# A change to a kernel

A Trainium2 kernel in Tile. Each change is traced through the code before it is run; then its result is given, and at the end why.

## The inputs

From the reference program:

~~~python
D_MODEL = 1024
BATCH = 1
SEQ = 256
DEPTH = 2
CHUNK = 64
Q_BLOCK = 128
LN_EPS = 1e-5
DEEPNORM_ALPHA = (2 * DEPTH) ** 0.25
DEEPNORM_BETA = (8 * DEPTH) ** -0.25
D_FF = 2816
FFN_RES = 0.5
H_A = 8
HD_A = 64
ROT_A = HD_A // 4
ROPE_THETA = 500000.0
A_W = H_A * 2 * HD_A
H_B = 16
P_B = 64
D_INNER = H_B * P_B
G_B = 2
N_B = 128
CONV_B = 4
CONV_DIM = D_INNER + 2 * G_B * N_B
H_C = 16
HD_C = 64
C_W = H_C * HD_C
N_BRANCH = 3
BR_W = 1024
_SEGMENTS = (A_W, A_W, A_W, D_INNER, CONV_DIM, H_B, C_W, C_W, C_W, N_BRANCH * D_MODEL)
SPLIT_POINTS = tuple(int(v) for v in np.cumsum(_SEGMENTS)[:-1])
N_IN = int(sum(_SEGMENTS))
DEPTH_2 = 1
D_MIX = D_MODEL
HEAD_DIM = 64
GDN_HEADS = (D_MIX // 2) // HEAD_DIM
GDN_WIDTH = GDN_HEADS * HEAD_DIM
CONV_K = 4
SWA_Q_HEADS = (D_MIX // 2) // HEAD_DIM
SWA_KV_HEADS = 2
SWA_GROUP = SWA_Q_HEADS // SWA_KV_HEADS
SWA_Q_WIDTH = SWA_Q_HEADS * HEAD_DIM
SWA_KV_WIDTH = SWA_KV_HEADS * HEAD_DIM
WINDOW = 128
BLOCK = 128
N_GROUPS = 4
def setup_inputs(seed=0):
    out = dict(first_inputs(seed))
    for name, value in second_inputs(seed + 1).items():
        if name != "x":
            out[name + "_2"] = value
    return out
def setup_inputs(seed=0):
    import zlib
    import numpy as np
    out = dict(_drawn_inputs(seed))
    spreads = {}
    factors = {'gate_bias': 8.0,
     'diff_lambda': 3.077,
     'diff_subln_g': 8.0,
     'ssm_conv_b': 7.289,
     'ssm_D': 8.0,
     'ssm_norm_g': 8.0,
     'b_ada_2': 4.749,
     'gdn_out_norm_2': 3.968,
     'q_norm_2': 8.0,
     'k_norm_2': 8.0,
     'sinks_2': 64.0,
     'b_group_2': 24.557,
     'b_router_2': 27.769}
    for name, (base, spread) in spreads.items():
        noise = np.random.default_rng([zlib.crc32(name.encode()), seed]).standard_normal(out[name].shape)
        drawn = base * np.exp(spread * noise) if base else spread * noise
        out[name] = jnp.asarray(drawn.astype(out[name].dtype))
    for name, factor in factors.items():
        out[name] = (out[name] * factor).astype(out[name].dtype)
    return out
~~~

## The kernel

This version passes the check below. Parts that the changes do not touch are left out, as marked.

~~~python
import math
from contextlib import ExitStack
import concourse.bass as bass
import concourse.tile as tile
from concourse import mybir
F32 = mybir.dt.float32
F32R = mybir.dt.float32r
BF16 = mybir.dt.bfloat16
I32 = mybir.dt.int32
AF = mybir.ActivationFunctionType
ALU = mybir.AluOpType
AX = mybir.AxisListType
PSUM = bass.MemoryType.PSUM
D = 1024
S = 256
NB = 2
KD = 8
# ... lines 18 to 36 left out
K_ID, K_U, K_SUF, K_NU, K_NONE, K_STR, K_CAU, K_CHK = (128 * i for i in range(8))
def constants():
    import numpy as np
    i = np.arange(128)
    a, b = i[:, None], i[None, :]
    chk = np.zeros((128, 128))
# ... lines 43 to 49 stand in the diff
    ], axis=1).astype(np.float32)
    inv = np.float32(500000.0) ** (-np.arange(8, dtype=np.float32) * np.float32(2.0) / np.float32(16))
    ang = np.arange(S, dtype=np.float32)[:, None] * inv[None, :]
    rope = np.concatenate([np.cos(ang), np.sin(ang)], axis=1).astype(np.float32)
    inv2 = np.float32(10000.0) ** (-np.arange(32, dtype=np.float32) / np.float32(32))
    row = np.concatenate([np.tile(np.concatenate([inv2, i]), (128, 1)), a], axis=1).astype(np.float32)
    return {"ctab": t, "rope": rope, "levels": np.concatenate(levels, axis=1).astype(np.float32),
            "crow": row}
class Net:
    def __init__(self, ctx, tc, I):
        self.tc, self.nc, self.I = tc, tc.nc, I
        nc = self.nc
        E = ctx.enter_context
        self.const = E(tc.tile_pool(name="const", bufs=1))
        self.raw_p = E(tc.tile_pool(name="raw_p", bufs=4))
        self.hi_p = E(tc.tile_pool(name="hi_p", bufs=5))
        self.lo_p = E(tc.tile_pool(name="lo_p", bufs=5))
        self.big = E(tc.tile_pool(name="big", bufs=14))
        self.route_p = E(tc.tile_pool(name="route_p", bufs=1))
        self.ln_p = E(tc.tile_pool(name="ln_p", bufs=1))
        self.small = E(tc.tile_pool(name="small", bufs=2))
        self.s2 = E(tc.tile_pool(name="s2", bufs=8))
        self.s1 = E(tc.tile_pool(name="s1", bufs=4))
        self.s0 = E(tc.tile_pool(name="s0", bufs=3))
        self.pj = E(tc.tile_pool(name="pj", bufs=3, space=PSUM))
        self.acc = E(tc.tile_pool(name="acc", bufs=5, space=PSUM))
        self.dram = E(tc.tile_pool(name="dram", bufs=1, space=bass.MemoryType.DRAM))
        self.items, self.active = [], []
    def setup(self):
        nc, I = self.nc, self.I
        T = self.const.tile([128, 3 * 128], F32, name="ctab")
        nc.sync.dma_start(T[:, 0:128], I["ctab"][:, 0:128])
        self.ident, self.U, self.SUF = (T[:, o:o + 128] for o in (K_ID, K_U, K_SUF))
# ... lines 83 to 87 left out
    def setup1(self):
        nc, I, T = self.nc, self.I, self.ctab
        nc.sync.dma_start(T[:, 128:384], I["ctab"][:, 128:384])
        T2 = self.t8([128, 1, 640], F32, "ctab2")[:, 0, :]
# ... lines 92 to 94 left out
        B = self.const.tile([128, 704], BF16, name="bmask")
# ... lines 96 to 108 left out
    def t8(self, shape, dt, name):
        t = self.big.tile([128, 2048], dt, name=name, tag="b8")
        n = shape[1] * shape[2]
        return t[:, :n].rearrange("p (a b) -> p a b", a=shape[1])
    def bank(self, shape, name="y", pj=False):
        t = self.pj.tile([128, 512], F32, name="ps", tag="ps") if pj else self.acc.tile([128, 512], F32, name=name, tag="y")
        n = 1
        for v in shape[1:]:
            n *= v
        t = t[:, :n]
        if len(shape) == 3:
            return t.rearrange("p (a b) -> p a b", a=shape[1])
        return t
    def sc(self, shape, dt, name, prv=False):
        n = 1
        for v in shape[1:]:
            n *= v
        if prv:
            t = self.s0.tile([128, 512], dt, name=name, tag="sp")
        elif n <= 256:
            t = self.s1.tile([128, 256], dt, name=name, tag="sh")
        else:
            t = self.s2.tile([128, 512], dt, name=name, tag="sc")
        t = t[:, :n]
        if len(shape) == 2:
            return t
        if len(shape) == 3:
            return t.rearrange("p (a b) -> p a b", a=shape[1])
        return t.rearrange("p (a b c) -> p a b c", a=shape[1], b=shape[2])
    def W(self, src, a, b, fn):
        self.items.append(("w", src, a, b, fn))
    def DO(self, fn):
        self.items.append(("do", fn))
    def GO(self, fn, name, n=1):
        self.items.append(("go", fn, name, n))
    def JOIN(self, *names):
        self.items.append(("join", names))
    def step(self, only=None):
        for c in list(self.active):
            if only is not None and c[2] not in only:
                continue
            for _ in range(c[1]):
                if next(c[0], self) is self:
                    self.active.remove(c)
                    break
    def execute(self, ahead=2):
        ws = [it for it in self.items if it[0] == "w"]
        loaded, nxt = [], 0
        for it in self.items:
            if it[0] == "do":
                it[1]()
            elif it[0] == "go":
# ... lines 161 to 167 stand in the diff
                    nxt += 1
                it[4](*loaded.pop(0))
                self.step()
        while self.active:
            self.step()
    def wload(self, src, a, b):
        n = a * b
        raw = self.raw_p.tile([128, 1024], F32, name="raw", tag="raw")
        rv = raw[:, :n].rearrange("p (a b) -> p a b", a=a)
        srcs = src if isinstance(src, list) else [(slice(0, b), src)]
# ... lines 178 to 181 left out
        self.split(hi[:, :n], lo[:, :n], raw[:, :n])
        return (hi[:, :n].rearrange("p (a b) -> p a b", a=a), lo[:, :n].rearrange("p (a b) -> p a b", a=a))
    def mm3(self, out, ah, al, bh, bl, start, stop):
        mm = self.nc.tensor.matmul
        mm(out, ah, bh, start=start, stop=False)
        mm(out, ah, bl, start=False, stop=False)
        mm(out, al, bh, start=False, stop=stop)
    def split(self, hi, lo, src):
        self.nc.scalar.copy(hi, src)
        self.nc.vector.tensor_tensor(lo, src, hi.bitcast(F32), op=ALU.subtract)
    def split_s(self, hi, lo, src, scale):
        self.nc.scalar.activation(hi, src, AF.Copy if isinstance(scale, float) else AF.Identity, scale=scale)
        self.nc.vector.scalar_tensor_tensor(lo, src, scale, hi.bitcast(F32), op0=ALU.mult, op1=ALU.subtract)
# ... lines 195 to 198 left out
    def transposes(self, src, n=4):
        pt = self.bank([128, n, 128])
        for k in range(n):
            self.nc.tensor.transpose(pt[:, k, :], src[:, k * 128:(k + 1) * 128], self.ident)
        return pt
    def mm_tok(self, ys, tb, ah, al, wh, wl, start, stop):
        mm = self.nc.tensor.matmul
        t = slice(tb * 128, tb * 128 + 128)
        for j, y in enumerate(ys):
            c = slice(j * 512, min(j * 512 + 512, wh.shape[1]))
            mm(y, ah[:, t], wh[:, c], start=start, stop=False)
            mm(y, ah[:, t], wl[:, c], start=False, stop=False)
        for j, y in enumerate(ys):
            c = slice(j * 512, min(j * 512 + 512, wh.shape[1]))
            mm(y, al[:, t], wh[:, c], start=False, stop=stop)
    def tok(self, xT, w, c0, fn, n=512, lead=False):
        kn = 1024 // n
        parts = KD // kn
        st = {}
        def one(j, wh, wl, tb):
            xh, xl = xT()
            for q in range(kn):
                k = kn * j + q
                self.mm_tok([st["ys"][tb]], tb, xh[:, k, :], xl[:, k, :], wh[:, q, :], wl[:, q, :], k == 0, k == KD - 1)
        def tile(j):
            def run(wh, wl):
                if j == 0:
                    st["ys"] = [self.pj.tile([128, 512], F32, name="ps", tag="ps")[:, 0:n] for _ in range(NB)]
                    st["w"] = []
                st["w"].append((wh, wl))
                if lead:
                    if j == parts - 1:
                        for tb in range(NB):
                            for i, wt in enumerate(st["w"]):
                                one(i, *wt, tb)
                else:
                    for tb in range(NB):
                        one(j, wh, wl, tb)
                if j == parts - 1:
                    fn(*st["ys"])
            return run
        for j in range(parts):
            self.W(w[:, kn * j:kn * j + kn, c0:c0 + n], kn, n, tile(j))
    def fm(self, xT, w, c0, fn):
        st = {}
        def tile(j):
            def run(wh, wl):
                xh, xl = xT()
                if j == 0:
                    st["a"] = (wh, wl)
                    return
                ps = self.pj.tile([128, 512], F32, name="ps", tag="ps").rearrange("p (a b) -> p a b", a=2)
                for q in range(2):
                    c = slice(q * 128, q * 128 + 128)
                    for k in range(KD):
                        h, l = st["a"] if k < 4 else (wh, wl)
                        self.mm3(ps[:, q, :], h[:, k % 4, c], l[:, k % 4, c], xh[:, k, :], xl[:, k, :], k == 0, k == KD - 1)
                fn(ps)
            return run
        for j in range(2):
            self.W(w[:, 4 * j:4 * j + 4, c0:c0 + 256], 4, 256, tile(j))
    def narrow(self, xT, w, c0, fn):
        nc = self.nc
        def post(y):
            yield
            pd = self.bank([128, 2, 16])
            for tb in range(NB):
                nc.tensor.transpose(pd[:, tb, :], y[0:16, tb * 128:tb * 128 + 128], self.ident[0:16, 0:16])
            yield from fn(pd)
        def run(wh, wl):
            xh, xl = xT()
            ps = self.pj.tile([128, 512], F32, name="ps", tag="ps")[0:16, 0:S]
            for k in range(KD):
                self.mm3(ps, wh[:, k, :], wl[:, k, :], xh[:, k, :], xl[:, k, :], k == 0, k == KD - 1)
            y = self.sc([128, S], F32, "nar")
# ... lines 274 to 290 stand in the diff
                        one(k, (wh, wl), tb)
                    return
                st["w"].append((wh, wl))
                if k == kt - 1:
                    for tb in range(NB):
                        for i, wt in enumerate(st["w"]):
                            one(kt - last + i, wt, tb)
# ... lines 298 to 304 stand in the diff
        def pre():
            t = self.t8([128, 2, D], F32, "lngb")
            for i, src in enumerate((g, b)):
                nc.sync.dma_start(t[:, i, :], src.rearrange("(o n) -> o n", o=1).broadcast_to([128, D]))
            st["gb"] = t
            st["x"] = self.t8([128, NB, D], F32, "x")
            if mod:
                st["m"] = self.modrows(0, 1, "gain1")
                st["h"] = self.t8([128, NB, D], F32, "h1")
        def fn(tb, ys):
            x = S_["x"][:, tb, :]
            sb = self.small.tile([128, 2, 6], F32, name="st", tag="st")
            for n in range(2):
                c = slice(n * 512, n * 512 + 512)
# ... lines 319 to 324 left out
            for n in range(2):
                c = slice(n * 512, n * 512 + 512)
                nc.vector.scalar_tensor_tensor(x[:, c], x[:, c], mv[:, 0:1], st["gb"][:, 0, c], op0=ALU.subtract, op1=ALU.mult)
# ... lines 328 to 334 left out
        return pre, fn
    def to_T(self, S_, x):
        xh = self.t8([128, KD, S], F32R, "xh")
        xl = self.t8([128, KD, S], F32R, "xl")
        for tb in range(NB):
            for j in range(2):
                pt = self.transposes(x[:, tb, j * 512:(j + 1) * 512])
                o = (slice(None), slice(4 * j, 4 * j + 4), slice(tb * 128, tb * 128 + 128))
                self.split(xh[o], xl[o], pt)
        S_["xT"] = (xh, xl)
    def ffn(self, S_, w_in, w_out, g, b, mod=False):
# ... lines 346 to 350 left out
        def h_tile(kk):
            if kk % 8 == 0:
                H[kk // 8] = (self.t8([128, KD, S], F32R, "hh"), self.t8([128, KD, S], F32R, "hl"))
            h, l = H[kk // 8]
            return h[:, kk % 8, :], l[:, kk % 8, :]
        def lead():
            st = {"w": []}
            def tile(j):
                def run(wh, wl):
                    st["w"].append((wh, wl))
                    if j < 3:
                        return
                    hs = []
                    for tb in range(NB):
                        t = slice(tb * 128, tb * 128 + 128)
                        xh, xl = xT()
                        ps = self.pj.tile([128, 512], F32, name="ps", tag="ps")
                        for s in range(2):
                            for k in range(KD):
                                h, l = st["w"][2 * s + k // 4]
                                self.mm3(ps[:, s * 256:(s + 1) * 256], xh[:, k, t], xl[:, k, t], h[:, k % 4, :], l[:, k % 4, :],
                                         k == 0, k == KD - 1)
                        sg = self.sc([128, 256], F32, "sg", True)
                        nc.scalar.activation(sg, ps[:, 0:256], AF.Silu)
                        nc.vector.scalar_tensor_tensor(sg, sg, 0.5, ps[:, 256:512], op0=ALU.mult, op1=ALU.mult)
                        hs.append(sg)
                    o = [h_tile(0), h_tile(1)]
                    def post():
                        for tb in range(NB):
                            t = slice(tb * 128, tb * 128 + 128)
                            pt = self.transposes(hs[tb], 2)
                            self.split(H[0][0][:, 0:2, t], H[0][1][:, 0:2, t], pt)
                        yield
                    self.active.append((post(), 1, "post"))
                return run
            for j in range(4):
                c0 = (j // 2) * D_FF
                self.W(win[:, 4 * (j % 2):4 * (j % 2) + 4, c0:c0 + 256], 4, 256, tile(j))
        def pair(f):
            st = {}
            def gate(ps):
                st["sg"] = sg = self.sc([128, 2, S], F32, "sg", True)
                nc.scalar.activation(sg, ps, AF.Silu)
            def up(ps):
# ... lines 395 to 400 left out
                self.split(h[:, k:k + 2, :], l[:, k:k + 2, :], sg)
# ... lines 402 to 406 left out
        pre, fn = self.finisher(S_, g, b, mod)
        self.outp(lambda k: (H[k // 8][0][:, k % 8, :], H[k // 8][1][:, k % 8, :]), wout, KF, fn, pre=pre)
    def columns(self, l, L):
        nc, I = self.nc, self.I
# ... lines 411 to 422 left out
        V = self.ln_p.tile([128, 3, 16], F32, name="ssmv", tag="ssmv")
# ... lines 424 to 428 left out
        C = self.ln_p.tile([128, 128], F32, name="cols", tag="cols")
# ... lines 430 to 441 left out
        nc.vector.tensor_reduce(ld, lp, axis=AX.X, op=ALU.add)
# ... lines 443 to 449 left out
    def mixer(self, S_, l, L):
        nc, I = self.nc, self.I
# ... lines 452 to 458 left out
        def values(name, n):
            def fn(*ps):
# ... lines 461 to 484 left out
        def zgate(n):
            def fn(*ps):
# ... lines 487 to 498 left out
        def gate(r):
# ... lines 500 to 502 left out
            def fn(ps, j):
# ... lines 504 to 508 left out
        def branch(r, o, i):
            wb = I["w_branch"][l, r].rearrange("(k p) n -> p k n", p=128)
            def fn(ps, j):
# ... lines 512 to 533 left out
        wo = I["w_mix_out"][l].rearrange("(k p) n -> p k n", p=128)
        pre, fn = self.finisher(S_, I["ln2_g"][l], I["ln2_b"][l])
# ... lines 536 to 619 left out
    def pipe(self, n, stages, rest, ready=None):
        for t in range(n + len(stages) - 1):
            while ready is not None and not ready(t):
                yield
            for i in reversed(range(len(stages))):
                if 0 <= t - i < n:
                    stages[i](t - i)
            for _ in range(rest):
                yield
    def softplus(self, out, x, n):
# ... lines 630 to 632 left out
        ts, tt = nc.vector.tensor_scalar, nc.vector.tensor_tensor
# ... lines 634 to 637 left out
        tt(s, e, a, op=ALU.mult)
        tt(s2, s, s, op=ALU.mult)
# ... lines 640 to 643 left out
        tt(a, a, s, op=ALU.mult)
        nc.vector.scalar_tensor_tensor(out, x, 0.0, a, op0=ALU.max, op1=ALU.add)
    def steps(self, L, pd):
        nc = self.nc
        V = L["V"]
# ... lines 649 to 664 left out
    def conv(self, L, j, ps):
# ... lines 666 to 676 left out
        dst = L["X"][f // 8][:, f % 8:f % 8 + 2, :]
        nc.scalar.activation(dst, a, AF.Tanh, scale=0.5)
        nc.vector.scalar_tensor_tensor(dst, dst, 1.0, a, op0=ALU.add, op1=ALU.mult)
    def mamba(self, L):
        nc = self.nc
        X, V, dt, dA, eb, zs = (L[k] for k in ("X", "V", "dt", "dA", "eb", "zs"))
# ... lines 683 to 698 left out
        P = {}
# ... lines 700 to 711 left out
        def s2(h):
# ... lines 713 to 715 left out
            py, e = P["y"], P.pop(("e", h))
# ... lines 717 to 752 left out
    def stick(self, L):
        nc = self.nc
        nu, none = self.NU[:, 0:128], self.NU[:, 128:129].to_broadcast([128, 128])
        P = {}
        flat = lambda a: a.rearrange("p a b -> p (a b)")
        def s1(t):
            qT, kT = L["qc"], L["kc"]
            p = slice(64 * (t % 2), 64 * (t % 2) + 64)
            A, B = self.bank([128, 2, S]), self.bank([128, 2, 128])
# ... lines 762 to 785 left out
        def s2(t):
# ... lines 787 to 791 left out
            A = self.bank([128, 2, S])
# ... lines 793 to 818 left out
    def setup2(self):
        nc, I = self.nc, self.I
# ... lines 821 to 832 left out
        V = self.const.tile([128, 192], F32, name="vec2")
# ... lines 834 to 842 left out
        nc.tensor.transpose(ps, R, self.ident)
        C = self.const.tile([128, 128], F32, name="cols2")
        nc.vector.tensor_copy(C, ps)
        nc.scalar.activation(C[:, 112:120], C[:, 112:120], AF.Silu)
        nc.vector.tensor_scalar(C[:, 120:121], C[:, 120:121], 0.5, None, op0=ALU.mult)
        self.c2 = C
# ... lines 849 to 852 left out
    def rope2(self, tabs):
        nc, I = self.nc, self.I
        P = self.sc([128, 2], I32, "pos")
# ... lines 856 to 878 left out
        for g in ("q_norm_2", "k_norm_2"):
            T = tabs[:, len(self.rot), :, :, :]
            gv = self.v2[g].rearrange("p (a b) -> p a b", a=2)
            for tb in range(NB):
                for i, x in enumerate((c, s)):
                    nc.vector.tensor_tensor(T[:, tb, i, :].rearrange("p (a b) -> p a b", a=2), gv,
                                            x[:, tb:tb + 1, :].to_broadcast([128, 2, 32]), op=ALU.mult)
            self.rot[g] = T
    def modulation(self):
        nc, I = self.nc, self.I
        w = I["w_ada_2"][0].rearrange("(k p) n -> p k n", p=128)
        M = self.const.tile([128, 48], F32, name="mod")
        for s in range(6):
            acc = self.t8([128, 1, 1024], F32, "macc")[:, 0, :]
            for k in range(KD):
                raw = self.raw_p.tile([128, 1024], F32, name="raw", tag="raw")
                nc.sync.dma_start(raw, w[:, k, s * 1024:(s + 1) * 1024])
                yield
                c = self.c2[:, 112 + k:113 + k]
                if k == 0:
                    nc.vector.tensor_scalar(acc, raw, c, None, op0=ALU.mult)
                else:
                    nc.vector.scalar_tensor_tensor(acc, raw, c, acc, op0=ALU.mult, op1=ALU.add)
# ... lines 902 to 905 left out
            nc.vector.tensor_tensor(M[:, 8 * s:8 * s + 8], pm, self.c2[:, 8 * s:8 * s + 8], op=ALU.add)
        for i, s in ((0, 1), (1, 4)):
            nc.vector.scalar_tensor_tensor(M[:, 8 * s:8 * s + 8], M[:, 8 * s:8 * s + 8], 1.0,
                                           self.c2[:, 48 + 8 * i:56 + 8 * i], op0=ALU.add, op1=ALU.mult)
        yield
        pt = self.bank([128, 128])
        nc.tensor.transpose(pt[0:48, :], M, self.ident)
# ... lines 913 to 916 left out
    def modrows(self, s0, s1, name):
        t = self.t8([128, 2, D], F32, name)
        for i, s in enumerate((s0, s1)):
            row = self.mod[8 * s:8 * s + 8, :].rearrange("(o f) p -> o (f p)", o=1)
            self.nc.sync.dma_start(t[:, i, :], row.broadcast_to([128, D]))
        return t
    def modnorm(self, x, G, out):
# ... lines 924 to 929 left out
        self.rsqrt(ss[:, 0:1], ss[:, 0:1], 1.0 / D, EPS2)
        for n in range(2):
            c = slice(n * 512, n * 512 + 512)
# ... lines 933 to 935 left out
    def block2(self, S_, us):
        nc, I = self.nc, self.I
        w = I["w_in_2"][0].rearrange("(k p) n -> p k n", p=128)
        xT = lambda: S_["xT"]
        B = {"done": set()}
        self.B = B
        def alloc():
            B["X"] = (self.t8([128, 8, S], F32, "gqk"), self.t8([128, 4, S], F32, "gv"))
            t = self.big.tile([128, 2048], F32, name="sqkv", tag="b8")
            B["QV"] = t[:, 0:1536].rearrange("p (t n) -> p t n", t=2)
# ... lines 946 to 955 stand in the diff
                nc.scalar.copy(B["QV"][:, tb, 0:512].rearrange("p (j a d) -> p a j d", a=2, j=4),
                               ps[tb].rearrange("p (a j d) -> p a j d", a=2, j=4))
        def kv_out(*ps):
            for tb in range(NB):
                nc.scalar.copy(B["QV"][:, tb, 512:768], ps[tb])
# ... lines 961 to 968 left out
        self.narrow(xT, w, 2048, lambda pd: self.gates(B, pd))
        for j in (2, 3, 0, 1, 4, 5):
            self.fm(xT, w, j * 256, lambda ps, j=j: self.conv2(B, j, ps))
            if j == 3:
                self.GO(lambda: self.gdn(B), name="gdn")
# ... lines 974 to 984 stand in the diff
        for q in range(2):
            f = 2 * j + q
            cw = lambda i: self.c2[:, 64 + i * 12 + f:65 + i * 12 + f]
            nc.scalar.activation(a[:, q, :], ps[:, q, :], AF.Copy, scale=cw(3))
            for d in range(1, 4):
                nc.vector.scalar_tensor_tensor(a[:, q, d:], ps[:, q, 0:S - d], cw(3 - d), a[:, q, d:],
                                               op0=ALU.mult, op1=ALU.add)
        f = 2 * j
        dst = B["X"][f // 8][:, f % 8:f % 8 + 2, :]
        nc.scalar.activation(dst, a, AF.Tanh, scale=0.5)
        nc.vector.scalar_tensor_tensor(dst, dst, 1.0, a, op0=ALU.add, op1=ALU.mult)
        B["done"].add(j)
    def gates(self, B, pd):
# ... lines 998 to 1000 left out
        nc.vector.tensor_tensor(g, pd[:, :, 0:8], self.v2["dt_bias_2"].rearrange("p (o h) -> p o h", o=1).to_broadcast([128, 2, 8]), op=ALU.add)
# ... lines 1002 to 1007 left out
        nc.vector.tensor_tensor(g, g, self.v2["a_log_2"].rearrange("p (o h) -> p o h", o=1).to_broadcast([128, 2, 8]), op=ALU.mult)
# ... lines 1009 to 1021 left out
        while not all(n in B["done"] for n in names):
            yield
    def gdn(self, B):
        nc = self.nc
        X = B["X"]
        heads = lambda a: a.rearrange("p (h d) -> p h d", h=8)
        wide = lambda a, n=8: a.rearrange("p (h o) -> p h o", o=1).to_broadcast([128, n, 64])
        qk = self.t8([128, NB, 1024], F32, "gqkt")
        vk = self.t8([128, 4, 512], F32, "gvk")
        vb, kb = vk[:, 0:2, :], vk[:, 2:4, :]
        T = [self.t8([128, 8, S], F32, "gqkT"), self.t8([128, 4, S], F32, "gkbT")]
        qT, kT, kbT = T[0][:, 0:4, :], T[0][:, 4:8, :], T[1]
        def back(tb, j, src):
            pt = self.transposes(src)
            nc.scalar.copy(T[j // 2][:, 4 * (j % 2):4 * (j % 2) + 4, tb * 128:tb * 128 + 128], pt)
        for j in (1, 0, 2):
            yield from self.need(B, "gates", 2 * j, 2 * j + 1)
            for tb in range(NB):
                t = slice(tb * 128, tb * 128 + 128)
                pt = self.bank([128, 4, 128])
                for k in range(4):
                    f = 4 * j + k
                    nc.tensor.transpose(pt[:, k, :], X[f // 8][:, f % 8, t], self.ident)
# ... lines 1045 to 1047 left out
                else:
# ... lines 1049 to 1051 left out
                    nc.vector.tensor_reduce(ss, heads(sq), axis=AX.X, op=ALU.add)
# ... lines 1053 to 1056 left out
                    if j == 1:
                        nc.vector.tensor_tensor(heads(kb[:, tb, :]), o, wide(B["beta"][:, tb, :]), op=ALU.mult)
                yield
            if j < 2:
                for tb in range(NB):
                    back(tb, j, qk[:, tb, j * 512:(j + 1) * 512])
                    if j == 1:
# ... lines 1064 to 1070 stand in the diff
        for tb in range(NB):
            t = slice(tb * 128, tb * 128 + 128)
            for b in range(2):
                m0 = tb * 8 + b * 4
                p = slice(64 * b, 64 * b + 64)
                pl = self.bank([128, 4, 128])
                for i in range(4):
                    h = 2 * i + b
                    nc.tensor.matmul(pl[:, i, :], g[:, tb, h:h + 1].to_broadcast([128, 128]), self.U, start=True, stop=False)
# ... lines 1080 to 1084 left out
                    nc.tensor.matmul(pq[:, i, :], kT[p, i, t], qT[p, i, t], start=True, stop=True)
                for i in range(4):
                    h = 2 * i + b
                    nc.scalar.activation(AT[:, m0 + i, :], pl[:, i, :], AF.Exp, bias=nG[:, tb, h:h + 1])
                nc.vector.tensor_tensor(MT[:, m0:m0 + 4, :], AT[:, m0:m0 + 4, :], pk, op=ALU.mult)
                nc.vector.tensor_tensor(AT[:, m0:m0 + 4, :], AT[:, m0:m0 + 4, :], pq, op=ALU.mult)
# ... lines 1091 to 1096 stand in the diff
            nc.tensor.matmul(pu[:, h, :], Xt[:, m, :], vb[:, 0, h * 64:(h + 1) * 64], start=True, stop=True)
        v0 = self.sc([128, 512], F32, "v0")
        nc.scalar.copy(v0, pu.rearrange("p a b -> p (a b)"))
        yield
        pS = self.bank([128, 4, 64])
        for h in range(8):
            c = slice(h * 64, (h + 1) * 64)
            nc.tensor.matmul(pS[64 * (h % 2):64 * (h % 2) + 64, h // 2, :], kd[:, c], v0[:, c], start=True, stop=True)
        S1 = self.sc([128, 4, 64], F32, "S1")
        nc.scalar.copy(S1, pS)
        zs, O = B["zO"][:, 0:2, :], B["zO"][:, 2:4, :]
        yield from self.need(B, "z")
        def attn(tb, vv):
# ... lines 1110 to 1114 left out
            if tb == 0:
                nc.scalar.copy(O[:, 0, :], pf)
# ... lines 1117 to 1120 left out
            nc.scalar.activation(sq, O[:, tb, :], AF.Square)
            ss = self.small.tile([128, 8], F32, name="ss8", tag="ss8")
            nc.vector.tensor_reduce(ss, heads(sq), axis=AX.X, op=ALU.add)
            self.rsqrt(ss, ss, 1.0 / HD, EPS2)
            nc.vector.tensor_tensor(ov, ov, wide(ss), op=ALU.mult)
            nc.vector.tensor_tensor(O[:, tb, :], O[:, tb, :], zs[:, tb, :], op=ALU.mult)
# ... lines 1127 to 1134 stand in the diff
        for b in range(2):
            p = slice(64 * b, 64 * b + 64)
            pk = self.bank([128, 4, 64])
            pq = self.bank([128, 4, 64])
            for i in range(4):
                nc.tensor.matmul(pk[:, i, :], kbT[p, i, 128:256], S1[p, i, :], start=True, stop=True)
                nc.tensor.matmul(pq[:, i, :], qT[p, i, 128:256], S1[p, i, :], start=True, stop=True)
            e = eG[:, 0, :].rearrange("p (i b o) -> p i b o", b=2, o=1)[:, :, b, :].to_broadcast([128, 4, 64])
# ... lines 1143 to 1145 left out
        nc.vector.tensor_tensor(r1, vb[:, 1, :], r1, op=ALU.subtract)
# ... lines 1147 to 1149 left out
        for h in range(8):
            m = 8 + (h % 2) * 4 + h // 2
            nc.tensor.matmul(pu[:, h, :], Xt[:, m, :], r1[:, h * 64:(h + 1) * 64], start=True, stop=True)
        v1 = self.sc([128, 512], F32, "v1")
        nc.scalar.copy(v1, pu.rearrange("p a b -> p (a b)"))
        yield
        attn(1, v1)
        yield
# ... lines 1158 to 1215 stand in the diff
        heads = lambda a: a.rearrange("p (h d) -> p h d", h=n)
        tab = self.rot[gain][:, tb, :, :]
        sq = self.sc([128, w], F32, "sq2")
        nc.scalar.activation(sq, src, AF.Square)
        ss = self.small.tile([128, 8], F32, name="ss8b", tag="ss8b")[:, 0:n]
        nc.vector.tensor_reduce(ss, heads(sq), axis=AX.X, op=ALU.add)
        self.rsqrt(ss, ss, 1.0 / HD, EPS2)
        nc.vector.tensor_tensor(heads(src), heads(src), ss.rearrange("p (h o) -> p h o", o=1).to_broadcast([128, n, 64]), op=ALU.mult)
        c, s = (tab[:, i, :].rearrange("p (o d) -> p o d", o=1).to_broadcast([128, n, 64]) for i in range(2))
# ... lines 1225 to 1228 left out
        nc.vector.tensor_tensor(d4[:, :, 0, :], d4[:, :, 0, :], s4[:, :, 1, :], op=ALU.subtract)
        nc.vector.tensor_tensor(d4[:, :, 1, :], d4[:, :, 1, :], s4[:, :, 0, :], op=ALU.add)
    def swa(self, B):
        nc = self.nc
        QV = B["QV"]
        V = QV[:, :, 640:768]
        bank = lambda shape: self.bank(shape, pj=True)
        T = self.t8([128, 5, S], F32, "sqkT")
# ... lines 1237 to 1244 left out
        for tb in range(NB):
            t = slice(tb * 128, tb * 128 + 128)
            pt = bank([128, 4, 128])
            for j in range(4):
                nc.tensor.transpose(pt[:, j, :], QV[:, tb, j * 128:(j + 1) * 128], self.ident)
            nc.scalar.copy(T[:, 0:4, t], pt)
            pt = bank([128, 128])
            nc.tensor.transpose(pt, QV[:, tb, 512:640], self.ident)
            nc.scalar.copy(T[:, 4, t], pt)
# ... lines 1254 to 1256 left out
        P = {}
        def s1(h):
            b, j = h // 4, h % 4
            p = slice(64 * b, 64 * b + 64)
# ... lines 1261 to 1265 left out
            nc.vector.tensor_reduce(mx[:, 0:1], x[:, 0:128], axis=AX.X, op=ALU.max)
            nc.vector.tensor_reduce(mx[:, 1:2], x[:, 128:384], axis=AX.X, op=ALU.max)
# ... lines 1268 to 1276 left out
        def s2(h):
            pr, mx = P[h]
            pt = bank([128, 3, 128])
            for i in range(3):
                nc.tensor.transpose(pt[:, i, :], pr[:, i * 128:(i + 1) * 128], self.ident)
            wT = self.sc([128, 3, 128], F32, "wT")
            nc.scalar.copy(wT, pt)
            P[h] = (wT, mx)
        def s3(h):
            wT, mx = P.pop(h)
            b = h // 4
            po = bank([128, 2, 64])
            vc = slice(b * 64, b * 64 + 64)
            nc.tensor.matmul(po[:, 0, :], wT[:, 0, :], V[:, 0, vc], start=True, stop=True)
            nc.tensor.matmul(po[:, 1, :], wT[:, 1, :], V[:, 0, vc], start=True, stop=False)
            nc.tensor.matmul(po[:, 1, :], wT[:, 2, :], V[:, 1, vc], start=False, stop=True)
            for tb in range(NB):
                nc.vector.tensor_scalar(O[:, tb, h * 64:(h + 1) * 64], po[:, tb, :], mx[:, 2 + tb:3 + tb], None, op0=ALU.mult)
        yield from self.pipe(8, (s1, s2, s3), 1)
        for tb in range(NB):
            pt = bank([128, 4, 128])
# ... lines 1298 to 1305 stand in the diff
        def pre():
            B["gt"] = self.modrows(2, 5, "gates")
            B["G"] = self.modrows(3, 4, "gain2")
            B["h"] = self.t8([128, NB, D], F32, "h2")
            wr = self.hi_p.tile([128, 1024], F32, name="hi", tag="hi")[:, 0:288].rearrange("p (k n) -> p k n", k=KD)
            nc.sync.dma_start(wr[:, :, 0:4], I["w_group_2"][0].rearrange("(p k) n -> p k n", k=KD))
            nc.sync.dma_start(wr[:, :, 4:36], I["w_router_2"][0].rearrange("(p k) n -> p k n", k=KD))
            B["wr"] = wr
        def fn(tb, ys):
            x = S_["x"][:, tb, :]
            for n in range(2):
                c = slice(n * 512, n * 512 + 512)
# ... lines 1318 to 1320 left out
            h = B["h"][:, tb, :].rearrange("p (k q) -> p q k", k=KD)
            v = lambda a: a.rearrange("p (q k) -> p q k", k=KD)
            self.modnorm(x, B["G"], lambda n, t, s: (h[:, 64 * n:64 * n + 64, :], v(t), v(s)))
        return pre, fn
    def expert_gu(self, e):
        nc, I = self.nc, self.I
        ts = []
        for j in range(2):
            t = self.big.tile([128, 2048], F32, name="wgu", tag="b8").rearrange("p (k s n) -> p k s n", k=4, s=2)
            for s, nm in ((0, "w_gate_2"), (1, "w_up_2")):
                nc.sync.dma_start(t[:, :, s, :], I[nm][0, e].rearrange("(p k) n -> p k n", k=KD)[:, 4 * j:4 * j + 4, :])
            ts.append(t)
        return lambda k: [(slice(0, 512), ts[k // 4][:, k % 4, :, :].rearrange("p s n -> p (s n)"))]
    def expert_d(self, e):
        t = self.t8([128, 2, D], F32, "wd")
        self.nc.sync.dma_start(t, self.I["w_down_2"][0, e].rearrange("(p k) n -> p k n", k=2))
        return t
    def rows_of(self, nm, idx):
# ... lines 1339 to 1342 left out
        nc.gpsimd.indirect_dma_start(out=t, out_offset=None, in_=src, in_offset=bass.IndirectOffsetOnAxis(ap=idx, axis=0),
                                     bounds_check=32 * 128 - 1, oob_is_err=False)
        return t
    def extra_gu(self, idx):
        ts = [self.rows_of(nm, idx).rearrange("p (k n) -> p k n", k=KD) for nm in ("w_gate_2", "w_up_2")]
        return lambda k: [(slice(s * 256, s * 256 + 256), ts[s][:, k, :]) for s in range(2)]
    def extra_d(self, idx):
        return self.rows_of("w_down_2", idx).rearrange("p (k n) -> p k n", k=2)
    def route(self, B):
        nc, I = self.nc, self.I
        ts, tt, stt, red = nc.vector.tensor_scalar, nc.vector.tensor_tensor, nc.vector.scalar_tensor_tensor, nc.vector.tensor_reduce
        h = B["h"]
        hT = self.t8([128, KD, S], F32, "h2T")
        for tb in range(NB):
            for j in range(2):
                pt = self.transposes(h[:, tb, j * 512:(j + 1) * 512])
                o = hT[:, 4 * j:4 * j + 4, tb * 128:tb * 128 + 128]
                (nc.scalar.copy if j else nc.vector.tensor_copy)(o, pt)
        pr = self.bank([128, 2, 36])
        for tb in range(NB):
            for k in range(KD):
                nc.tensor.matmul(pr[:, tb, :], hT[:, k, tb * 128:tb * 128 + 128], B["wr"][:, k, :], start=k == 0, stop=k == KD - 1)
        B["t"] = []
        for tb in range(NB):
            th = self.raw_p.tile([128, 1024], F32R, name="raw", tag="raw")
            tl = self.raw_p.tile([128, 1024], F32R, name="raw", tag="raw")
            B["t"].append((th, tl))
        K = self.route_p
        R = self.t8([128, 2, 512], F32, "rt")
# ... lines 1372 to 1380 left out
        row = lambda a, n: a[:, 0:n].rearrange("p (o n) -> p o n", o=1).to_broadcast([128, 2, n])
        wide = lambda a, n: a.to_broadcast([128, 2, n])
        BIG = 64.0
        lg, el = new(4), new(32)
        tt(lg, pr[:, :, 0:4], row(self.v2["b_group_2"], 4), op=ALU.add)
        tt(el, pr[:, :, 4:36], row(self.v2["b_router_2"], 32), op=ALU.add)
        tmp, ix = new(8), new(1)
        def first_max(x, n, mx, out):
            red(mx, x, axis=AX.X, op=ALU.max)
            t = tmp[:, :, 0:n]
            tt(t, x, wide(mx, n), op=ALU.is_equal)
            ts(t, t, -BIG, BIG, op0=ALU.mult, op1=ALU.add)
            tt(t, t, row(self.iota, n), op=ALU.add)
            red(ix, t, axis=AX.X, op=ALU.min)
            tt(out, row(self.iota, n), wide(ix, n), op=ALU.is_equal)
        oh, m0, e4, pg = new(4), new(1), new(4), new(1)
        first_max(lg, 4, m0, oh)
        tt(e4, lg, wide(m0, 4), op=ALU.subtract)
        nc.scalar.activation(e4, e4, AF.Exp)
        red(pg, e4, axis=AX.X, op=ALU.add)
        g8, ig = new(4, 8), new(8)
        for tb in range(NB):
            tt(g8[:, tb, :, :], el[:, tb, :].rearrange("p (g e) -> p g e", g=4),
               oh[:, tb, :].rearrange("p (g o) -> p g o", o=1).to_broadcast([128, 4, 8]), op=ALU.mult)
            red(ig[:, tb, :], g8[:, tb, :, :].rearrange("p g e -> p e g"), axis=AX.X, op=ALU.add)
# ... lines 1406 to 1409 left out
        e2, c1, c2 = new(1), new(1), new(1)
        tt(e2, m2, m1, op=ALU.subtract)
# ... lines 1412 to 1414 left out
        tt(c2, c1, e2, op=ALU.mult)
        s1, s2, A = new(32), new(32), new(32)
# ... lines 1417 to 1422 left out
        tt(A, s1, s2, op=ALU.add)
# ... lines 1424 to 1490 left out
    def activate(self, u):
        nc = self.nc
        gu = u["gu"]
# ... lines 1494 to 1499 left out
        pt = self.bank([128, 4, 128])
# ... lines 1501 to 1575 left out
    def batch(self, B, b, us):
# ... lines 1577 to 1579 left out
        def places():
            P = pool.tile([128, 1024], F32R, name=tag, tag=tag).rearrange("p (t s) -> p t s", t=2)
# ... lines 1582 to 1591 left out
        def weights():
            P = st["P"]
# ... lines 1594 to 1604 left out
        def gather(k):
            P = st["P"]
# ... lines 1607 to 1615 left out
    def moe(self, S_, B, us, out):
# ... lines 1617 to 1631 left out
        todo = {}
# ... lines 1633 to 1696 left out
    def network(self, S_, out):
        I = self.I
# ... lines 1699 to 1718 left out
    def second(self, S_, out):
        us = [self.pair(j) for j in range(16)]
        self.block2(S_, us)
        self.DO(lambda: self.moe(S_, self.B, us, out))
def tile_kernel(ctx, tc, I, out):
    n = Net(ctx, tc, I)
    n.setup()
    S_ = {"x": n.t8([128, NB, D], F32, "x")}
# ... lines 1727 to 1748 left out
~~~

## The check

Each version is built for the chip and then run in the instruction-level simulator with its race detector on. The run must end, and the outputs must be finite and agree with the reference within bounds. A version can fail by a data race, a semaphore race, a deadlock, NaN or inf, wrong values, a read of memory that it has not written, or a refusal by the build. The simulator fills memory that was never written with NaN and refuses most reads of bytes that still belong to an earlier tile. Tile gives a tile its slot at its first write; tiles of one tag take their slots in the order in which the code first writes them, while other ready work may be reordered; a deadlock over slots is found when the kernel is built. The race detector takes semaphore waits and drains, with what follows from them, as order. Queue order serves between TensorE's matmuls and transposes, except in the row-tile case below; on another engine it does not order a compute instruction's write after an earlier compute instruction's read, whatever the distance. It also counts as data races, when nothing orders them, two engines on one PSUM bank and 32-partition quadrant, reads included; two matmuls from different row tiles of one tiling mode into one bank and quadrant; and two Pool instructions in which different Q7 cores both read or both write the same 16 partitions, the cores being counted from each operand's start partition. A wait on an engine's compute instruction covers its earlier compute instructions. Most reads of SBUF or PSUM bytes last written under another tensor's name are refused, padding included.

## Change 1, to the kernel above

~~~diff
--- before.py
+++ after.py
@@ -43,7 +43,7 @@
     chk[0, :64] = NEG
     up = np.where(b > a, NEG, 0.0)
     strict = np.where(a >= b, NEG, 0.0)
-    levels = [((a >> l) + 1 == (b >> l)) & ((b >> l) % 2 == 1) for l in range(7)]
+    levels = [((a >> l) + 1 == (b >> l)) & ((b >> l) % 2 == 1) for l in range(4, 7)] + [a // 16 % 2 == np.arange(2)[None, :]]
     t = np.concatenate([
         a == b, a <= b, a > b, -1.0 * (a > b), -np.ones((128, 128)),
         strict, np.where(a > b, NEG, 0.0), chk, up, strict, up,
@@ -161,7 +161,7 @@
                 self.active.append((it[1](), it[3], it[2]))
             elif it[0] == "join":
                 while any(c[2] in it[1] for c in self.active):
-                    self.step(it[1])
+                    self.step()
             else:
                 while nxt < len(ws) and len(loaded) <= ahead:
                     loaded.append(self.wload(*ws[nxt][1:4]))
@@ -274,17 +274,18 @@
             nc.scalar.copy(y[0:16, :], ps)
             self.active.append((post(y), 1, "narrow"))
         self.W(w[:, :, c0:c0 + 16], KD, 16, run)
-    def outp(self, aT, w, kt, fn, last=4, pre=None):
+    def outp(self, aT, w, kt, fn, last=4, pre=None, order=None, join={}, pre_at=None):
         st = {}
+        order = order or range(kt)
         def one(k, wt, tb):
-            ah, al = aT(k)
+            ah, al = aT(order[k])
             self.mm_tok(st["ys"][tb], tb, ah, al, wt[0][:, 0, :], wt[1][:, 0, :], k == 0, k == kt - 1)
         def tile(k):
             def run(wh, wl):
                 if k == 0:
                     st["ys"] = [[self.bank([128, 512]) for _ in range(2)] for _ in range(NB)]
                     st["w"] = []
-                if k == max(kt - 10, 0) and pre is not None:
+                if k == (max(kt - 10, 0) if pre_at is None else pre_at) and pre is not None:
                     pre()
                 if k < kt - last:
                     for tb in range(NB):
@@ -298,7 +299,9 @@
                         fn(tb, st["ys"][tb])
             return run
         for k in range(kt):
-            self.W(w[:, k:k + 1, :], 1, D, tile(k))
+            if k in join:
+                self.JOIN(join[k])
+            self.W(w[:, order[k]:order[k] + 1, :], 1, D, tile(k))
     def finisher(self, S_, g, b, mod=False):
         nc = self.nc
         st = {}
@@ -946,10 +949,11 @@
             self.active.append((self.rope2(t[:, 1536:2048].rearrange("p (g t i d) -> p g t i d", g=2, t=2, i=2)), 1, "rope2"))
             B["zO"] = self.t8([128, 4, 512], F32, "gzo")
         self.DO(alloc)
-        def merged():
-            if "m" not in B:
-                B["m"] = (self.t8([128, KD, S], F32R, "mh"), self.t8([128, KD, S], F32R, "ml"))
-            return B["m"]
+        def merged(i):
+            if ("m", i) not in B:
+                t = self.t8([128, 8, S], F32R, "merged")
+                B["m", i] = (t[:, 0:4, :], t[:, 4:8, :])
+            return B["m", i]
         B["merged"] = merged
         def q_out(*ps):
             for tb in range(NB):
@@ -974,11 +978,12 @@
         self.tok(xT, w, 2576, kv_out, n=256)
         self.tok(xT, w, 1536, z_out)
         self.GO(lambda: self.swa(B), name="swa")
-        self.JOIN("gdn", "swa")
-        self.DO(lambda: us[0]["gu"]())
+        self.JOIN("swa")
+        B["prefetch"] = lambda: us[0]["gu"]()
         wo = I["w_out_2"][0].rearrange("(k p) n -> p k n", p=128)
         pre, fn = self.gated(S_, B)
-        self.outp(lambda k: (B["m"][0][:, k, :], B["m"][1][:, k, :]), wo, KD, fn, pre=pre)
+        self.outp(lambda k: [a[:, k % 4, :] for a in B["m", k // 4]], wo, KD, fn, pre=pre, order=(4, 5, 6, 7, 0, 1, 2, 3),
+                  join={4: "gdn"}, pre_at=4)
     def conv2(self, B, j, ps):
         nc = self.nc
         a = self.sc([128, 2, S], F32, "cv", True)
@@ -1064,7 +1069,7 @@
                         back(tb, 2, kb[:, tb, :])
                     yield
         g, nG, eG = B["g"], B["nG"], B["eG"]
-        kd = self.sc([128, 512], F32, "kd")
+        kd = kb[:, 0, :]
         nc.vector.tensor_tensor(heads(kd), heads(qk[:, 0, 512:1024]), wide(eG[:, 1, :]), op=ALU.mult)
         AT = self.t8([128, 16, 128], F32, "gAT")
         MT = self.t8([128, 16, 128], F32, "gMT")
@@ -1091,6 +1096,7 @@
                 yield
         Xt = self.t8([128, 16, 128], F32, "gXt")
         yield from self.inverse(MT, Xt)
+        B["prefetch"]()
         pu = self.bank([128, 8, 64])
         for h in range(8):
             m = (h % 2) * 4 + h // 2
@@ -1127,8 +1133,8 @@
         def put(tb):
             pt = self.transposes(O[:, tb, :])
             t = slice(tb * 128, tb * 128 + 128)
-            mh, ml = B["merged"]()
-            self.split_s(mh[:, 0:4, t], ml[:, 0:4, t], pt, self.c2[:, 120:121])
+            mh, ml = B["merged"](0)
+            self.split_s(mh[:, :, t], ml[:, :, t], pt, self.c2[:, 120:121])
         attn(0, v0)
         yield
         r1 = self.sc([128, 512], F32, "r1")
@@ -1158,58 +1164,78 @@
         put(1)
     def inverse(self, MT, Xt):
         nc = self.nc
+        tt = nc.vector.tensor_tensor
         X = self.t8([128, 16, 128], F32, "gX")
-        lv = self.raw_p.tile([128, 1024], F32, name="raw", tag="raw")[:, 0:896].rearrange("p (l n) -> p l n", l=7)
-        nc.sync.dma_start(lv, self.I["levels"].rearrange("p (l n) -> p l n", l=7))
-        CL = {}
-        def masked(l, j):
-            if l not in CL:
-                CL.clear()
-                CL[l] = self.t8([128, 16, 128], F32, "gC")
-            C = CL[l][:, j, :]
-            mk = lv[:, l, :].rearrange("p (o n) -> p o n", o=1).to_broadcast([128, 4, 128])
-            nc.gpsimd.tensor_tensor(C, MT[:, j, :], mk, op=ALU.mult)
-            return C
-        I4 = self.ident.rearrange("p (o n) -> p o n", o=1).to_broadcast([128, 4, 128])
+        lv = self.raw_p.tile([128, 1024], F32, name="raw", tag="raw")[:, 0:386]
+        nc.sync.dma_start(lv, self.I["levels"])
+        nc.gpsimd.memset(X, 0.0)
+        nc.gpsimd.memset(Xt, 0.0)
+        half = lv[:, 384:386]
+        A = self.sc([128, 512], F32, "sub")
+        for g in range(4):
+            p = slice(32 * g, 32 * g + 32)
+            tt(A[p, :].rearrange("p (i x m) -> p i x m", i=16, x=2), MT[p, :, p].rearrange("p m (x i) -> p i x m", x=2),
+               half[p, :].rearrange("p (o x u) -> p o x u", o=1, u=1).to_broadcast([32, 16, 2, 16]), op=ALU.mult)
+        yield
+        E = self.sc([128, 512], F32, "sub")
+        nc.vector.transpose(E, A)
+        F = self.sc([128, 16, 16], F32, "subm")
+        Ev = E.rearrange("p (i b j) -> p i b j", i=16, b=2)
+        nc.vector.scalar_tensor_tensor(F, Ev[:, :, 0, :], -1.0, Ev[:, :, 1, :], op0=ALU.mult, op1=ALU.subtract)
+        Z = self.sc([128, 256], F32, "subz")
+        nc.gpsimd.memset(Z, 0.0)
+        nc.gpsimd.memset(Z[:, 0:256:17], 1.0)
+        Z = Z.rearrange("p (c j) -> p c j", c=16)
+        for i in range(1, 16):
+            t = self.sc([128, i, i], F32, "subt")
+            tt(t, Z[:, 0:i, 0:i], F[:, i:i + 1, 0:i].to_broadcast([128, i, i]), op=ALU.mult)
+            nc.vector.tensor_reduce(Z[:, 0:i, i], t, axis=AX.X, op=ALU.add)
+            if i % 4 == 0:
+                yield
+        for dst, z, cp in ((Xt, Z.rearrange("p c j -> p j c"), nc.vector.tensor_copy), (X, Z, nc.scalar.copy)):
+            A = self.sc([128, 512], F32, "sub")
+            tt(A.rearrange("p (q b r) -> p q b r", q=16, b=2), z.rearrange("p q (o r) -> p q o r", o=1).to_broadcast([128, 16, 2, 16]),
+               half.rearrange("p (o b u) -> p o b u", o=1, u=1).to_broadcast([128, 16, 2, 16]), op=ALU.mult)
+            E = self.sc([128, 512], F32, "sub")
+            nc.vector.transpose(E, A)
+            for g in range(4):
+                p = slice(32 * g, 32 * g + 32)
+                cp(dst[p, :, p].rearrange("p m (x q) -> p q x m", x=2), E[p, :].rearrange("p (q x m) -> p q x m", q=16, x=2))
+        yield
         js = [slice(4 * q, 4 * q + 4) for q in range(4)]
-        C = {}
-        for q in range(4):
-            nc.vector.tensor_tensor(Xt[:, js[q], :], I4, masked(0, js[q]), op=ALU.subtract)
-        for q in range(4):
-            C[q] = masked(1, js[q])
-        yield
-        for q in range(4):
+        C, Y = {}, {}
+        def masked(t):
+            if t < 12:
+                l, q = t // 4, t % 4
+                C[t] = self.sc([128, 4, 128], F32, "gC")
+                nc.gpsimd.tensor_tensor(C[t], MT[:, js[q], :],
+                                        lv[:, l * 128:l * 128 + 128].rearrange("p (o n) -> p o n", o=1).to_broadcast([128, 4, 128]), op=ALU.mult)
+        def first(t):
+            q = t % 4
+            masked(t + 1)
+            c = C.pop(t)
+            py = self.bank([128, 4, 128])
+            for k in range(4):
+                nc.tensor.matmul(py[:, k, :], c[:, k, :], X[:, 4 * q + k, :], start=True, stop=True)
+            Y[t] = self.sc([128, 4, 128], F32, "gY")
+            nc.scalar.copy(Y[t], py)
+        def second(t):
+            q = t % 4
+            pz = self.bank([128, 4, 128])
+            y = Y.pop(t)
+            for k in range(4):
+                nc.tensor.matmul(pz[:, k, :], y[:, k, :], Xt[:, 4 * q + k, :], start=True, stop=True)
+            tt(Xt[:, js[q], :], Xt[:, js[q], :], pz, op=ALU.subtract)
+        def third(t):
+            if t >= 8:
+                return
+            q = t % 4
             pt = self.bank([128, 4, 128])
             for k in range(4):
                 nc.tensor.transpose(pt[:, k, :], Xt[:, 4 * q + k, :], self.ident)
             nc.scalar.copy(X[:, js[q], :], pt)
-            yield
-        Y = {}
-        def first(l, q):
-            py = self.bank([128, 4, 128])
-            for k in range(4):
-                nc.tensor.matmul(py[:, k, :], C[q][:, k, :], X[:, 4 * q + k, :], start=True, stop=True)
-            Y[q] = self.sc([128, 4, 128], F32, "gY")
-            nc.scalar.copy(Y[q], py)
-            if l < 6:
-                C[q] = masked(l + 1, js[q])
-        def second(l, q):
-            if l < 6:
-                pz = self.bank([128, 4, 128])
-                for k in range(4):
-                    nc.tensor.matmul(pz[:, k, :], Xt[:, 4 * q + k, :], Y[q][:, k, :], start=True, stop=True)
-                nc.vector.tensor_tensor(X[:, js[q], :], X[:, js[q], :], pz, op=ALU.subtract)
-            pz = self.bank([128, 4, 128])
-            for k in range(4):
-                nc.tensor.matmul(pz[:, k, :], Y[q][:, k, :], Xt[:, 4 * q + k, :], start=True, stop=True)
-            nc.vector.tensor_tensor(Xt[:, js[q], :], Xt[:, js[q], :], pz, op=ALU.subtract)
-        todo = [(l, q) for l in range(1, 7) for q in range(4)]
-        first(*todo[0])
-        for a, b in zip(todo, todo[1:] + [None]):
-            if b is not None:
-                first(*b)
-            second(*a)
-            yield
+        masked(0)
+        yield from self.pipe(12, (first, second, third), 1)
     def rotate2(self, src, n, gain, tb):
         nc = self.nc
         w = n * 64
@@ -1298,8 +1324,8 @@
             for k in range(4):
                 nc.tensor.transpose(pt[:, k, :], O[:, tb, k * 128:(k + 1) * 128], self.ident)
             t = slice(tb * 128, tb * 128 + 128)
-            mh, ml = B["merged"]()
-            self.split(mh[:, 4:8, t], ml[:, 4:8, t], pt)
+            mh, ml = B["merged"](1)
+            self.split(mh[:, :, t], ml[:, :, t], pt)
             yield
     def gated(self, S_, B):
         nc, I = self.nc, self.I
~~~

### Trace

1. Hunks in order.
 - `levels`: seven 128-column masks become three (l=4,5,6) plus a [128,2] half mask, 386 columns.
 - `execute`: JOIN steps every active generator.
 - `outp`: `order`, `join`, `pre_at`; weights are fetched in `order`.
 - `merged(i)`: two `b8` tiles, each holding hi and lo of four k rows.
 - Block 2: JOIN on "swa" only; prefetch moves into `gdn`; order 4..7,0..3; JOIN "gdn" before k=4; `pre` at k=4.
 - `kd` becomes `kb[:, 0, :]`.
 - `inverse`: 16x16 substitution on VectorE, then three levels through `pipe`. Tags `sc`, `sh`, `b8`, `raw`, `y`.
 - `put` and the `swa` tail write `merged(0)` and `merged(1)`.

2. Table. `range(4, 7)` gives 3*128 = 384 columns; `a // 16 % 2 == np.arange(2)` is [128,2]. The view `[:, 0:386]` is filled by one DMA and `half = lv[:, 384:386]`. The level slices reach l=2, column 383. The widths agree.

3. First pack. With p=32g+16b+j, `A` column 32i+16x+m holds MT[p, m, 32g+16x+i]*half[p,x], zero unless x=b. All four g and all 512 columns are written, so no NaN bytes. Shapes are [32,16,2,16] for out and both inputs. The inputs `MT[p..]` and `half[p..]` start in the same quadrant, which meets the Trainium skill's VectorE rule on two SBUF inputs. Each pattern has three free dims, matching its 3-D tensor_tensor layout.

4. Transpose. The Trainium skill's VectorE page says a DVE transpose works on independent 32x32 blocks. So E[32g+16x+m, 32i+16b+j] = A[32g+16b+j, 32i+16x+m]. `F` = -E(b=0) - E(b=1), one term being zero: F[i,j] = -L[i,j] for block (g,x), matrix m. The skill gives no dtype limit for this transpose; both operands are F32.

5. Substitution. `Z` is zeroed, then 0,17,...,255 are set to 1: the diagonal of [16,16]. At i=1: t[0,0]=Z[0,0]*F[1,0], Z[0,1]=-L10. At i=7: Z[c,7]=sum over j<7 of Z[c,j]F[7,j], c<7. At i=15: 225 elements, within 256. Each column read was finished at an earlier i, or is identity/zero. This is X[i,c] = -sum L[i,j]X[j,c], with Z[c,j]=X[j,c]. The old start `I4 - masked(0)` has the same sign.

6. Unpack. For Xt, z[q=j, r=c]; `A` column 32q+16b+r is masked by half, and the transpose gives E[32g+16b+r, 32q+16x+m]. The copy writes Xt[32g+16b+c, m, 32g+16x+j] = X[j,c] for b=x and zero otherwise. X uses z[q=c, r=j], giving the untransposed matrix. Everything outside the 32x32 diagonal squares comes from the two full Pool memsets. Are those ordered before the copies? They overlap the same tiles, and Tile tracks write-after-write, so the copy waits. All Pool operands start at partition 0, so each Q7 core keeps its own partitions.

7. Levels. `first`: c^T X = L X. `second`: Y^T Xt = (X L X)^T, subtracted from Xt. `third` transposes Xt into X. Pipe step T runs third(T-2), second(T-1), first(T). first(4) needs X of q=0 from third(0), traced at T=2; first(8) needs third(4), at T=6. The last trip first(11) calls masked(12), a no-op; third stops at t=8. No key is popped before it is written: masked(0) precedes, masked(t+1) comes inside first(t).

8. Slots of `sh` (4): F and Z live across yields, plus one t, is three. Is rotation blocked by the long F and Z? Slots come from a free pool, so t reuses the others. A key rotation in `swa` shows `sq2` of 128 columns, short-lived. Where `gates` keeps g, nG, eG and beta is left out; no guess is made. For `sc` (8): at most two `gC`, one or two `gY`, three `sub`, while `kd` has gone.

9. `kd` over `kb`. The last readers of kb[:,0,:] are the transposes in `back(0, 2, ...)`; the write follows in code, so Tile orders it. kb has no later printed reader. The name stays gvk.

10. `b8` (14). At the prefetch: x, gzo, gvk, gqkT, gkbT, gAT, gXt, sqkv, sqkT, perhaps a tile for swa's O, merged(1) = 11; two wgu make 13; merged(0) 14. MT, gX and gqkt have no later reader. The count fits, and swa's tiles go sooner or later without needing gdn. `pre` adds three only after gdn has joined.

11. PSUM `y` (5). outp k=0 takes four for `ys` and holds them through gdn's end. Does gdn then get stuck on one? Inverse uses py, pz, pt, each emptied by its own copy or subtract. The state loop is tighter: `pk = self.bank`, `pq = self.bank`, with matmuls alternating pk, pq. With one slot, pq's first write waits; pk's remaining three matmuls are ready and may be scheduled ahead, and pk can go once its readers are done. Those readers (1143 to 1145) are left out; they take pk and pq with `e`. VectorE may take only one PSUM tensor input per instruction, so a single instruction cannot need both. The slot moves on, though on scheduler reordering.

12. `outp` order. k=0..3 read `B["m", 1]`, fully written by the end of swa, which has joined. k=4..7 read `B["m", 0]`, after JOIN "gdn". `self.JOIN(join[k])` passes one string as one name. hi slots: k=4 to 7 plus `wr` is five of five; 7 takes the slot that 3 leaves, and 3 reads only merged(1). `B["prefetch"]` is set while items are built, before `execute` steps gdn.

13. JOIN with `self.step()`: generators were already interleaved by every W item; `step` walks a list copy. Generators still advance in code order, and Tile derives dependencies from the traced accesses.

14. Weighing. The arithmetic, layouts and first writes all check. The riskiest new access is pq's first write with `ys` holding four of five banks; single-PSUM-input readers after pk's matmuls let it proceed. The remaining doubt is a slot deadlock there or in `sh`. The forecast is a pass.

Verdict before the run: it passes the check (chance of passing: 72 in 100).

### Result

The version passed the check.

## Why change 1 passed

A near version deadlocked:

~~~text
DeadlockException: Deadlock detected!
Tile gXt_18844 (needed by I-18849, InstMemset from kernel.py::1171) is waiting for a slot of tag 'b8' of pool 'big' (bufs=14); all of that tag's slots are held by gAT_18342, gMT_18343, gX_18845, gain2_18825, gates_18822, gkbT_17871, gqkT_17870, gvk_17869, gzo_17532, wgu_18800, wgu_18803, wgu_18806, wgu_18809, x_17268.
If the tiles on a line above must be live at the same time, raise bufs= for their tag or give some of them another tag.
  line 1770, in kernel: with _tile.TileContext(nc) as tc:
~~~

From that version to this one (the hunks that bear on the fault; 3 others are left out):

~~~diff
--- before.py
+++ after.py
@@ -275,5 +275,5 @@
             self.active.append((post(y), 1, "narrow"))
         self.W(w[:, :, c0:c0 + 16], KD, 16, run)
-    def outp(self, aT, w, kt, fn, last=4, pre=None, order=None, join={}):
+    def outp(self, aT, w, kt, fn, last=4, pre=None, order=None, join={}, pre_at=None):
         st = {}
         order = order or range(kt)
@@ -286,5 +286,5 @@
                     st["ys"] = [[self.bank([128, 512]) for _ in range(2)] for _ in range(NB)]
                     st["w"] = []
-                if k == max(kt - 10, 0) and pre is not None:
+                if k == (max(kt - 10, 0) if pre_at is None else pre_at) and pre is not None:
                     pre()
                 if k < kt - last:
@@ -980,9 +980,9 @@
         self.GO(lambda: self.swa(B), name="swa")
         self.JOIN("swa")
-        self.DO(lambda: us[0]["gu"]())
+        B["prefetch"] = lambda: us[0]["gu"]()
         wo = I["w_out_2"][0].rearrange("(k p) n -> p k n", p=128)
         pre, fn = self.gated(S_, B)
         self.outp(lambda k: [a[:, k % 4, :] for a in B["m", k // 4]], wo, KD, fn, pre=pre, order=(4, 5, 6, 7, 0, 1, 2, 3),
-                  join={4: "gdn"})
+                  join={4: "gdn"}, pre_at=4)
     def conv2(self, B, j, ps):
         nc = self.nc
@@ -1097,4 +1097,5 @@
         Xt = self.t8([128, 16, 128], F32, "gXt")
         yield from self.inverse(MT, Xt)
+        B["prefetch"]()
         pu = self.bank([128, 8, 64])
         for h in range(8):
~~~

The place most easily broken is tag `b8` of pool `big`, 14 slots. Tiles needed only after gdn must not take slots that `inverse` still needs.

In the near version `self.DO(lambda: us[0]["gu"]())` ran right after `self.JOIN("swa")`, and `max(kt - 10, 0)` put `pre` at k=0. Both came before the JOIN on "gdn". The message shows four `wgu` tiles plus `gates` and `gain2` holding six slots. The other eight are x, gzo, gvk, gqkT, gkbT, gAT, gMT and gX, so the memset of `gXt` has none. By the code, `gates` and `gain2` serve `fn`, which follows all eight outp rows; rows 0 to 3 need merged(0) from gdn, and gdn needs `gXt`. That is a cycle. The deciding rule is Tile's slot rule, as the message reports it.

Here `pre_at=4` puts `pre` after the JOIN before k=4, and `B["prefetch"]()` stands after `yield from self.inverse(MT, Xt)`. None of the six can then precede `gXt`. At the prefetch gMT and gX have no later reader: x, gzo, gvk, gqkT, gkbT, gAT and gXt, with four wgu, make 11; merged(0) and a still unread merged(1) make 13. Swa's tiles drain without gdn.

The trace in hindsight. The forecast was right. Step 10 decided it, with step 1's order of `pre` after the JOIN: "`pre` adds three only after gdn has joined" is the true guard. Its "three" is loose: `pre` first writes only `gates` and `gain2`, the two that the message lists, while `h2` is first written in `fn` and takes its slot there.

Step 10 is false in "two wgu make 13; merged(0) 14". The message lists four wgu tiles, so its own list of 11 becomes 15, then 16, above 14. "The count fits" therefore does not follow; what saves it is that sqkv and sqkT free their slots without gdn.

Step 11 rested on left-out lines for the readers of pk and pq, step 8 on those of `gates`, and step 10 guessed at O. The build settles that neither the `y`, `sh` nor `b8` slots deadlock; it settles nothing about a chip.

To carry over. When a prefetch or a `pre` is moved across a JOIN, list every tile that it first writes, and check that those whose release waits on the joined work leave slots enough for that work's own remaining tiles of the same tag.
